# A change to a kernel

A Trainium2 kernel in raw Bass. Each change is traced through the code before it is run; then its result is given, and at the end why.

## The inputs

From the reference program:

~~~python
D_MODEL = 1024
BATCH = 1
SEQ = 2048
DEPTH = 1
HEAD_DIM = 64
N_HEADS_A = 8
N_KV_A = 2
N_HEADS_B = 8
D_A = N_HEADS_A * HEAD_DIM
D_KV_A = N_KV_A * HEAD_DIM
D_B = N_HEADS_B * HEAD_DIM
D_MIX = D_A + D_B
D_IN = D_A + 2 * D_KV_A + 3 * D_B
D_FF = 4 * D_MODEL
D_PLE = 256
GRID_W = 64
ROPE_THETA = 10000.0
ROPE_HALF = HEAD_DIM // 2
Q_BLOCK = 128
DILATED_PATTERNS = ((128, 1), (512, 4), (2048, 16))
N_BUCKETS = 32
MAX_DISTANCE = 1024
EPS = 1e-6
NEG_BIG = -1e30
kernel_name = "hymba_axial_gqa_dilated_swa_encoder_layer"
_drawn_inputs = setup_inputs
def setup_inputs(seed: int = 0) -> dict:
    key = jax.random.key(seed)
    ks = jax.random.split(key, 20)
    nrm = lambda k, shape, scale: jax.random.normal(k, shape, jnp.float32) * scale
    gain = lambda k, shape: 1.0 + 0.05 * jax.random.normal(k, shape, jnp.float32)
    return {
        "x": nrm(ks[0], (BATCH, SEQ, D_MODEL), 1.0),
        "p": nrm(ks[1], (DEPTH, BATCH, SEQ, D_PLE), 1.0),
        "w_in": nrm(ks[2], (DEPTH, D_MODEL, D_IN), D_MODEL ** -0.5),
        "g_attn_pre": gain(ks[3], (DEPTH, D_MODEL)),
        "g_q": gain(ks[4], (DEPTH, HEAD_DIM)),
        "g_k": gain(ks[5], (DEPTH, HEAD_DIM)),
        "g_out_a": gain(ks[6], (DEPTH, D_A)),
        "g_out_b": gain(ks[7], (DEPTH, D_B)),
        "w_out": nrm(ks[8], (DEPTH, D_MIX, D_MODEL), D_MIX ** -0.5),
        "g_attn_post": gain(ks[9], (DEPTH, D_MODEL)),
        "rel_bias": nrm(ks[10], (N_BUCKETS, N_HEADS_B), 0.5),
        "g_mlp_pre": gain(ks[11], (DEPTH, D_MODEL)),
        "w_ff1": nrm(ks[12], (DEPTH, D_MODEL, D_FF), D_MODEL ** -0.5),
        "w_ff2": nrm(ks[13], (DEPTH, D_FF, D_MODEL), D_FF ** -0.5),
        "g_mlp_post": gain(ks[14], (DEPTH, D_MODEL)),
        "g_ple": gain(ks[15], (DEPTH, D_MODEL)),
        "w_ple_gate": nrm(ks[16], (DEPTH, D_MODEL, D_MODEL), D_MODEL ** -0.5),
        "w_ple_proj": nrm(ks[17], (DEPTH, D_PLE, D_MODEL), D_PLE ** -0.5),
    }
def setup_inputs(seed=0):
    import zlib
    import numpy as np
    out = dict(_drawn_inputs(seed))
    spreads = {}
    factors = {'g_ple': 23.875}
    for name, (base, spread) in spreads.items():
        noise = np.random.default_rng([zlib.crc32(name.encode()), seed]).standard_normal(out[name].shape)
        drawn = base * np.exp(spread * noise) if base else spread * noise
        out[name] = __import__('jax').numpy.asarray(drawn.astype(out[name].dtype))
    for name, factor in factors.items():
        out[name] = (out[name] * factor).astype(out[name].dtype)
    return out
~~~

## The kernel

This version passes the check below. Parts that the changes do not touch are left out, as marked.

~~~python
import math
from contextlib import ExitStack
import numpy as np
import concourse.bass as bass
from concourse import mybir
from concourse.alu_op_type import AluOpType as ALU
F32 = mybir.dt.float32
F32R = mybir.dt.float32r
ACT = mybir.ActivationFunctionType
AXX = mybir.AxisListType.X
P = 128
D = 1024
S = 2048
HD = 64
NHA, NKV, NHB = 8, 2, 8
D_AB = 512
# ... lines 17 to 19 left out
KD = D // P
BT = 512
TT = BT // P
NBLK = S // BT
RES = 4
SUB = S // RES
PAD = 16
EPS = 1e-6
# ... lines 28 to 33 stand in the diff
TABLE_W = OWN_W + 7 * (P + 2 * PAD)
ROWS_W = TABLE_W + 8 * P
PAIRS = ((0, 0), (0, 1), (1, 0))
class Kit:
    def __init__(self, nc, ctx, phase):
        self.nc, self.ctx, self.phase = nc, ctx, phase
    def sb(self, name, shape, dt=F32):
        return self.ctx.enter_context(self.nc.sbuf_tensor(f"{self.phase}_{name}", shape, dt))
    def banks(self, n=8):
        return [self.ctx.enter_context(self.nc.psum_tensor(f"{self.phase}_bank{i}", [P, BANK], F32)) for i in range(n)]
    def sem(self, name):
        return self.ctx.enter_context(self.nc.semaphore(f"{self.phase}_{name}"))
    def sems(self, name, n):
        return [self.sem(f"{name}{i}") for i in range(n)]
# ... lines 48 to 66 stand in the diff
        rstd = k.sb("rstd", [P, 2])
        xn = k.sb("xn", [P, 2, D])
        xT = [[k.sb(f"xT{u}{h}", [P, KD, BT], F32R) for h in range(2)] for u in range(2)]
# ... lines 70 to 87 stand in the diff
        tp_done, hi_done, lo_done = (k.sem(n) for n in ("tp_done", "hi_done", "lo_done"))
        w_in_dma = k.sems("w_dma", NRAW)
        w_hi, w_lo, w_used = k.sem("w_hi"), k.sem("w_lo"), k.sem("w_used")
        pool_step = k.sem("pool_step")
        acc_done, evicted = k.sem("acc_done"), k.sem("evicted")
        qs_free = k.sem("qs_free")
        ks_free = k.sem("ks_free")
        qo_ready, ko_ready = k.sem("qo_ready"), k.sem("ko_ready")
        st_out = k.sems("st_out", TT)
        qo_out, ko_out = k.sems("qo_out", 2), k.sems("ko_out", 2)
        pad_out = k.sem("pad_out")
        z_done = k.sem("z_done")
        dve = k.sem("dve")
        head_rstd, var_step = k.sem("head_rstd"), k.sem("var_step")
# ... lines 102 to 113 stand in the diff
            with sp.Fori(0, NBLK // 2) as it:
                for u in range(2):
                    b = it * 2 + u
                    sp.dma_start(rope_t[:, u, :, :], rope[bass.ds(b * BT, BT), :].rearrange("(t p) c -> p t c", p=P)
                                 ).then_inc(rope_in, 16)
                    for i in range(NCH):
                        c = NCH * u + i
                        sp.wait_ge(w_lo, it * (2 * NCH) + c + 1)
                        sp.dma_start(w_raw[:, c % NRAW, :], w_in[i]).then_inc(w_in_dma[c % NRAW], 16)
                        if i % 2 == 0 and i // 2 < TT:
# ... lines 124 to 129 stand in the diff
                                sp.dma_start(scr["qA"][bass.ds(b * BT + t * P, P), :], qo[:, t % 2, :]
                                             ).then_inc(qo_out[t % 2], 16)
                        if i == 6:
                            for t in range(TT):
                                sp.wait_ge(ko_ready, b * TT + t + 1)
                                sp.dma_start(scr["kA"][bass.ds(b * BT + t * P, P), :], ko[:, t % 2, :]
                                             ).then_inc(ko_out[t % 2], 16)
            for s in (*qo_out, *ko_out):
# ... lines 138 to 143 stand in the diff
            pool.memset(zrow[:], 0.0).then_inc(z_done, 1)
# ... lines 145 to 153 stand in the diff
                    slot, half = c % NRAW, c % NSPL
                    pool.wait_ge(w_in_dma[slot], it * (16 * 2 * NCH // NRAW) + 16 * (c // NRAW + 1))
                    prev, pu = (c - NSPL) % NCH, (c - NSPL) // NCH
                    if prev == NCH - 1 or GROUP_OF[prev + 1] != GROUP_OF[prev]:
                        pool.wait_ge(evicted, it * (2 * NG * TT) + NG * TT * pu + TT + TT * GROUP_OF[prev] + TT)
                    else:
                        pool.wait_ge(w_used, it * 8 + 4 * pu + [0, 3, 5, 7].index(prev) + 2)
                    pool.sem_inc(pool_step, 1)
                    pool.tensor_scalar(w_sp[0][:, half, :], w_raw[:, slot, :], 1.0, 0.0, ALU.mult, ALU.add
                                       ).then_inc(w_hi, 1)
                    pool.wait_ge(w_hi, it * (2 * NCH) + c + 1)
                    pool.tensor_tensor(w_sp[1][:, half, :], w_raw[:, slot, :], w_sp[0][:, half, :].bitcast(F32),
                                       ALU.subtract).then_inc(w_lo, 1)
        @block.tensor
        def _(pe):
            def turn(nb, t):
                pe.wait_ge(xn_done, nb * TT + t + 1)
                for half in range(2):
                    if not (isinstance(nb, int) and t == 0):
                        pe.wait_ge(lo_done, (nb * TT + t) * 2 + half - 1)
                    for j in range(4):
# ... lines 175 to 181 stand in the diff
                for u in range(2):
                    b = it * 2 + u
                    pe.wait_ge(lo_done, b * (2 * TT) + 2 * TT)
                    for i in range(NCH):
                        c = NCH * u + i
                        g = GROUP_OF[i]
                        n_k = 8 if g == 1 else 4
                        width = CH // n_k
                        k0 = 4 if i > 0 and GROUP_OF[i - 1] == g else 0
                        first, last = k0 == 0, k0 + n_k == KD
                        pe.wait_ge(w_lo, it * (2 * NCH) + NRAW + c + 1)
                        w = [h[:, c % NSPL, :].rearrange("p (k n) -> p k n", k=n_k) for h in w_sp]
                        for t in range(TT):
                            if first:
                                pe.wait_ge(evicted, b * (NG * TT) + TT * g + t + 1)
                            for kk in range(n_k):
                                for q, (a, m) in enumerate(PAIRS):
                                    mm = pe.matmul(acc[t][:, 0:width], xT[u][a][:, k0 + kk, t * P:(t + 1) * P],
                                                   w[m][:, kk, :], start=first and kk == 0 and q == 0,
                                                   stop=last and kk == n_k - 1 and q == 2)
                            if last:
                                mm.then_inc(acc_done, 1)
                        if not last:
# ... lines 205 to 215 stand in the diff
                for half in range(2):
# ... lines 217 to 251 stand in the diff
                                    act.activation(st[:, t, :], acc[t][:], ACT.Copy,
                                                   scale=HD ** -0.5 if g == 2 else 1.0).then_inc(evicted, 1)
                                    act.wait_ge(evicted, b * (NG * TT) + TT + TT * g + t + 1)
                                    if g == 4:
                                        act.dma_start(scr["vB"][bass.ds(b * BT + t * P + PAD, P), :], st[:, t, :]
                                                      ).then_inc(st_out[t], 16)
                                    else:
                                        rows = scr[("qB", "kB")[g - 2]][bass.ds(b * BT + t * P, P), :].rearrange(
                                            "p (h c d) -> p h c d", h=NHB, c=2)
                                        for twice in range(2):
# ... lines 262 to 269 stand in the diff
                ve.wait_ge(ssq_done, nb * TT + t + 1)
                a, z = t % 2, t % 2 + 1
                ve.tensor_scalar(ms[:, a:z], ssq[:, a:z], 1.0 / D, EPS, ALU.mult, ALU.add).then_inc(var_step, 1)
                ve.wait_ge(var_step, nb * TT + t + 1)
                ve.reciprocal(rec[:, a:z], ms[:, a:z]).then_inc(rec_done, 1)
                ve.wait_ge(rstd_done, nb * TT + t + 1)
                if not (isinstance(nb, int) and t < 2):
                    ve.wait_ge(tp_done, (nb * TT + t) * 2 - 2)
                ve.scalar_tensor_tensor(out=xn[:, a, :], in0=x_t[:, t, :], scalar=rstd[:, a:z], in1=g_row[:],
                                        op0=ALU.mult, op1=ALU.mult).then_inc(xn_done, 1)
            def lo_part(nb, t, par):
                for half in range(2):
                    at = (slice(None), slice(4 * half, 4 * half + 4), slice(t * P, (t + 1) * P))
# ... lines 283 to 341 stand in the diff
    NC = 2 * G
    NR = 4
    with ExitStack() as ctx:
        k = Kit(nc, ctx, "mixa")
        ident = k.sb("ident", [P, P])
        fold = k.sb("fold", [P, HD])
        k_raw = k.sb("k_raw", [P, NT, NKV * 2 * HD])
        v_raw = k.sb("v_raw", [P, NT, NKV * HD])
        kT = [[k.sb(f"kT{g}{h}", [P, S], F32R) for h in range(2)] for g in range(NKV)]
# ... lines 351 to 361 left out
        scale = k.sb("scale", [P, 2, 2, G])
# ... lines 363 to 368 left out
        turned = [ctx.enter_context(nc.psum_tensor(f"mixa_turned{i}", [P, BANK], F32)) for i in range(2)]
        out_acc = [ctx.enter_context(nc.psum_tensor(f"mixa_out_acc{i}", [P, BANK], F32)) for i in range(2)]
        turn_banks = [turned[0][:], turned[1][:]] + [score[:, i * BANK:(i + 1) * BANK] for i in range(4)]
        const_in, kv_in, q_dma = k.sem("const_in"), k.sem("kv_in"), k.sem("q_dma")
# ... lines 373 to 375 left out
        sc_done, nm_done, exp_done = (k.sem(n) for n in ("sc_done", "nm_done", "exp_done"))
        t_done, hi_done, lo_done, pv_done = (k.sem(n) for n in ("t_done", "hi_done", "lo_done", "pv_done"))
# ... lines 378 to 383 stand in the diff
        @block.sync
        def _(sp):
            sp.dma_start(ident[:], ident_d).then_inc(const_in, 16)
            sp.dma_start(fold[:], fold_d).then_inc(const_in, 16)
            sp.dma_start(q_in[:], scr["qA"][0:P, :]).then_inc(q_dma, 16)
            sp.dma_start(k_raw[:], scr["kA"].rearrange("(j p) c -> p j c", p=P)).then_inc(kv_in, 16)
            sp.dma_start(v_raw[:], scr["vA"].rearrange("(j p) c -> p j c", p=P)).then_inc(kv_in, 16)
            sp.wait_ge(qt_done, 2)
            sp.dma_start(q_in[:], scr["qA"][P:2 * P, :]).then_inc(q_dma, 16)
            def store(g, row, count):
                sp.wait_ge(y_done, count)
                sp.dma_start(scr["yA"][row, g * G * HD:(g + 1) * G * HD], y_st[:, g, :]).then_inc(y_out[g], 16)
            def one(it, tile):
                store(1, bass.ds(it * P, P), it * 2 + 1)
# ... lines 398 to 408 stand in the diff
        @block.gpsimd
        def _(pool):
# ... lines 411 to 414 left out
            pool.sem_inc(pv_done, 2)
            pool.sem_inc(lo_done, 2)
            pool.sem_inc(half_done, 1)
            for s in y_out:
                pool.sem_inc(s, 16)
            def merged(U, w):
# ... lines 421 to 425 left out
                pool.tensor_tensor(dscaled[:], den[:, w, :, :], scale[:, w, :, :], ALU.mult).then_inc(merge, 1)
                pool.wait_ge(merge, U * MERGE + 2)
                pool.tensor_tensor(dsum[:], dscaled[:, 0, :], dscaled[:, 1, :], ALU.add).then_inc(merge, 1)
                pool.wait_ge(recip_done, U + 1)
                pool.tensor_tensor(factor[:, w, :, :], scale[:, w, :, :], rden[:].unsqueeze(1).broadcast_to([P, 2, G]),
                                   ALU.mult).then_inc(merge, 1)
            def summed(count, slot, stored):
                pool.wait_ge(half_done, count * 2)
                pool.wait_ge(y_out[slot], stored)
                pool.tensor_tensor(y_st[:, slot, :], y_half[:, 0, :], y_half[:, 1, :], ALU.add).then_inc(y_done, 1)
# ... lines 436 to 442 left out
        def _(pe):
# ... lines 444 to 450 left out
            def scores(V, g, c):
# ... lines 452 to 456 left out
                for j in range(2):
                    kc = 2 * half + j
                    at = 2 * (c % 2) + j
# ... lines 460 to 529 left out
        def _(act):
# ... lines 531 to 533 left out
            def exponential(V, par, c):
                half, h = c // G, c % G
                act.wait_ge(nm_done, V * NC + c + 1)
                act.activation(prob[par][:, h, half * 2 * BANK:(half + 1) * 2 * BANK],
                               score[:, 2 * (c % 2) * BANK:2 * (c % 2 + 1) * BANK], ACT.Exp,
                               bias=nmax[:, par, half, h:h + 1], accum_out=den[:, par, half, h:h + 1]
# ... lines 540 to 554 left out
            with act.Fori(0, NT) as it:
                for w in range(2):
                    U = it * 2 + w
                    for s in range(NT):
                        act.wait_ge(t_done, U * NT + s + 1)
                        act.wait_ge(pv_done, U * NT + s + 1)
                        act.activation(pT[0][:, s % NR, :], turned[s % 2][:], ACT.Copy).then_inc(hi_done, 1)
# ... lines 562 to 565 left out
                        if s == 3:
                            sums_out(U - 1, 1)
                            act.wait_ge(merge, U * MERGE + 1)
                            act.activation(scale[:, w, :, :], below[:], ACT.Exp).then_inc(scale_done, 1)
# ... lines 570 to 575 left out
        def _(ve):
            def query_lo(V, g, bank):
                ve.wait_ge(qt_hi, V + 1)
                lower = qT[g][HD:P, :, :].rearrange("p h n -> p (h n)")
                ve.tensor_tensor(lower, bank[HD:P, :], lower.bitcast(F32), ALU.subtract).then_inc(qt_lo, 1)
            def maximum(V, par, c):
                ve.wait_ge(sc_done, V * NC + c + 1)
                ve.tensor_reduce(nmax[:, par, c // G, c % G:c % G + 1], score[:, 2 * (c % 2) * BANK:
                                                                             2 * (c % 2 + 1) * BANK],
                                 AXX, ALU.max, negate=True).then_inc(nm_done, 1)
# ... lines 586 to 593 left out
            for n in range(2 * NT // 4):
                at = slice((n % 4) * BANK, (n % 4 + 1) * BANK)
# ... lines 596 to 603 left out
            with ve.Fori(0, NT) as it:
                for w in range(2):
                    U = it * 2 + w
                    for s in range(NT):
# ... lines 608 to 615 left out
                        if s == 5:
                            output(U * 2 + 1, 1 - w, 1)
                            ve.wait_ge(merge, U * MERGE + 3)
                            ve.reciprocal(rden[:], dsum[:]).then_inc(recip_done, 1)
                        if s == 7:
                            query_lo(U + 2, w, out_acc[1])
                        if s == 13:
                            ve.wait_ge(merge, U * MERGE + 4)
# ... lines 624 to 671 stand in the diff
    VT = NU + RES
    SW = S + 2 * PAD
    SLOTS = 4
    with ExitStack() as ctx:
        k = Kit(nc, ctx, "mixb")
        ident = k.sb("ident", [P, P])
        fold = k.sb("fold", [P, HD])
# ... lines 679 to 700 left out
        const_in, set_done = k.sem("const_in"), k.sem("set_done")
# ... lines 702 to 708 left out
        y_out = k.sems("y_out", 2)
# ... lines 710 to 712 left out
        block = ctx.enter_context(nc.Block())
        @block.sync
        def _(sp):
# ... lines 716 to 757 left out
            def one(h, par, nxt):
                load_next(h, nxt)
                next_tables(h, par, nxt)
                store(h - 1, 1 - par)
# ... lines 762 to 774 left out
        def _(pool):
# ... lines 776 to 812 left out
        def _(pe):
            def prepare(h, m):
# ... lines 815 to 818 left out
                src = q_in if m < 4 else k_in
# ... lines 820 to 823 left out
            def scores(N, par, n):
# ... lines 825 to 833 left out
                at = BANK
# ... lines 835 to 1012 left out
def feed_phase(nc, x, w_tail, gains, g_out, g_mlp_pre, g_ple, pT_d, ident_d, scr, out):
# ... lines 1014 to 1029 left out
    with ExitStack() as ctx:
        k = Kit(nc, ctx, "feed")
        ident = k.sb("ident", [P, P])
        gate_in = k.sb("gate_in", [P, 3, KD])
        g_row = k.sb("g_row", [P, 2, D])
        y_in = k.sb("y_in", [P, D])
        xn = k.sb("xn", [P, 2, D])
        junk = k.sb("junk", [P, 2, D], mybir.dt.bfloat16)
        ssq = k.sb("ssq", [P, 12, 2])
# ... lines 1039 to 1050 left out
        bank = k.banks()
        acc, tp, fb = bank[0:4], bank[4:6], bank[6:8]
        const_in = k.sem("const_in")
        w_dma = k.sems("w_dma", NR4)
        w_hi, w_lo, w_used, pool_step = k.sem("w_hi"), k.sem("w_lo"), k.sem("w_used"), k.sem("pool_step")
        sp_step = k.sem("sp_step")
# ... lines 1057 to 1065 left out
        block = ctx.enter_context(nc.Block())
# ... lines 1067 to 1143 left out
        def _(pool):
            pool.sem_inc(f_mul, 2)
            pool.sem_inc(o_done, 2)
            pool.sem_inc(p_lo, 1)
            for s in out_dma:
                pool.sem_inc(s, 16)
            def split(C, slot, half, nth):
                pool.wait_ge(w_dma[slot], nth * 16)
                if not (isinstance(C, int) and C < NSPL):
                    pool.wait_ge(w_used, C)
                pool.sem_inc(pool_step, 1)
                pool.tensor_scalar(w_sp[0][:, half, :], w_raw[:, slot, :], 1.0, 0.0, ALU.mult, ALU.add).then_inc(w_hi, 1)
                pool.wait_ge(w_hi, C + 1)
                pool.tensor_tensor(w_sp[1][:, half, :], w_raw[:, slot, :], w_sp[0][:, half, :].bitcast(F32),
                                   ALU.subtract).then_inc(w_lo, 1)
            for C in range(NG1):
                split(C, C % NR4, C % NSPL, C // NR4 + 1)
            with pool.Fori(0, NBLK // 2) as it:
                for i in range(2 * NCHB):
                    split(it * (2 * NCHB) + (NG1 + i), i % NR4, i % NSPL,
                          it * (2 * NCHB // NR4) + (NG1 // NR4 + i // NR4 + 1))
# ... lines 1165 to 1257 left out
        def _(act):
# ... lines 1259 to 1283 left out
            def turned_hi(i, t, gain, dst):
                for half in range(2):
                    act.wait_ge(tp_done, i * 2 + half + 1)
                    for j in range(4):
                        kk = 4 * half + j
                        ins = act.activation(dst[0][:, kk, t * P:(t + 1) * P], tp[half][:, j * P:(j + 1) * P], ACT.Copy,
                                             scale=gate_in[:, gain, kk:kk + 1])
# ... lines 1291 to 1360 left out
        def _(ve):
# ... lines 1362 to 1367 left out
            def normed(i, slot, T, t, src, parts=1):
                ve.wait_ge(rt_done, i + 1)
                if not (isinstance(T, int) and T < 2):
                    ve.wait_ge(tp_done, T * 2 - 2)
                for part in range(parts):
                    at = slice(part * (D // parts), (part + 1) * (D // parts))
                    ins = ve.tensor_scalar(xn[:, t % 2, at], src[:, at], rstd[:, slot, part:part + 1], None, ALU.mult)
                ins.then_inc(xn_done, 1)
            def turned_lo(i, t, gain, dst):
                for half in range(2):
                    ve.wait_ge(hi_done, i * 2 + half + 1)
                    for j in range(4):
                        kk = 4 * half + j
                        at = (slice(None), kk, slice(t * P, (t + 1) * P))
                        ins = ve.scalar_tensor_tensor(out=dst[1][at], in0=tp[half][:, j * P:(j + 1) * P],
# ... lines 1383 to 1413 left out
            def body(b, u):
# ... lines 1415 to 1422 left out
                for i, c in enumerate(FF):
                    if c[0] == "f":
                        hidden(c[1], c[2])
                    elif c[1] > 0 and c[3] == 3:
                        for t in range(TT):
# ... lines 1428 to 1433 left out
                            at = total[:, t, c[2] * BANK:(c[2] + 1) * BANK]
                            ve.tensor_tensor(at, acc[t][:], at, ALU.add).then_inc(ev_dve, 1)
# ... lines 1436 to 1452 left out
                def outputs(n):
                    for t in range(TT):
# ... lines 1455 to 1457 left out
                        ve.tensor_tensor(fs[:, t % 2, :], fb[t % 2][:], rl[:, t % 2, :], ALU.mult).then_inc(prod_done, 1)
# ... lines 1459 to 1461 left out
                        at = total[:, t, n * BANK:(n + 1) * BANK]
                        ve.tensor_tensor(at, fs[:, t % 2, :], at, ALU.add).then_inc(o_done, 1)
# ... lines 1464 to 1475 left out
def rope_constants():
# ... lines 1477 to 1482 left out
    cos, sin = np.cos(ang), np.sin(ang)
    return np.concatenate([cos, cos, -sin, sin], -1).astype(np.float32)
def bias_constants():
    m = np.arange(2 * BANK) - (BANK - 1)
    onehot = np.zeros((32, 8, 2 * BANK), np.float32)
    log_count = np.full((8, 2 * BANK), NEG, np.float32)
    for v, diff in enumerate((-3, -2, -1, None, 1, 2, 3, 0)):
        if diff is None:
            continue
        rel = RES * m + diff
        dist = np.abs(rel)
        count = (dist <= 64) * 1 + ((dist <= 256) & (rel % 4 == 0)) + ((dist <= 1024) & (rel % 16 == 0))
        large = 8 + (np.log(np.maximum(dist, 8).astype(np.float32) / np.float32(8)) / np.float32(math.log(128.0))
                     * np.float32(8)).astype(np.int32)
        bucket = np.where(rel > 0, 16, 0) + np.where(dist < 8, dist, np.minimum(large, 15))
# ... lines 1498 to 1504 stand in the diff
    xo = x[0][order]
    w = w_in[0]
    by_tile = lambda g: g.reshape(KD, P).T
# ... lines 1508 to 1518 stand in the diff
        "rope": rope_constants(),
        "ident": np.eye(P, dtype=np.float32),
        "fold": np.concatenate([np.eye(HD, dtype=np.float32)] * 2, 0),
        "w_tail": np.concatenate(ff + [chunked(w_out[0], 2, BANK), gate[:4], ple[:1], gate[4:], ple[1:]], 0),
        "g_out": by_tile(np.concatenate([g_out_a[0], g_out_b[0]])),
        "g_mlp_pre": by_tile(g_mlp_pre[0]),
        "g_ple": by_tile(g_ple[0]),
        "g_attn_pre": g_attn_pre[0], "g_q": g_q[0], "g_k": g_k[0],
# ... lines 1527 to 1541 stand in the diff
    import numpy as _np
    import concourse.bacc as _bacc
# ... lines 1544 to 1555 left out
~~~

## The check

Each version is built for the chip and then run in the instruction-level simulator with its race detector on. The run must end, and the outputs must be finite and agree with the reference within bounds. A version can fail by a data race, a semaphore race, a deadlock, NaN or inf, wrong values, a read of memory that it has not written, or a refusal by the build. The simulator fills memory that was never written with NaN and refuses most reads of bytes that still belong to an earlier tile.

## Change 1, to the kernel above

~~~diff
--- before.py
+++ after.py
@@ -28,6 +28,7 @@
 NEG = -1e30
 BANK = 512
 CH = 2048
+NBIAS = 33
 NRAW, NSPL = 3, 2
 VL = 2 * BANK
 OWN_W = 7 * P
@@ -48,19 +49,23 @@
 def row_broadcast(row):
     n = row.shape[-1]
     return bass.AP(row.tensor, row.offset, [[0, P], [1, n]])
-def project_phase(nc, x, w_in, g_pre, g_q, g_k, rope, ident_d, scr):
-    STEPS = 10
+def project_phase(nc, x, w_in, g_pre, g_q, g_k, rope, ident_d, rel_bias, onehot, scr):
+    STEPS_1, STEPS = 4, 10
     NCH = 9
     NG = 5
     GROUP_OF = [0, 0, 1, 2, 2, 3, 3, 4, 4]
+    NORM_AT = {0: (0, 1), 3: (2,), 5: (3,)}
     with ExitStack() as ctx:
         k = Kit(nc, ctx, "proj")
         ident = k.sb("ident", [P, P])
         g_row = k.sb("g_row", [P, D])
         gq_row = k.sb("gq_row", [P, HD])
         gk_row = k.sb("gk_row", [P, HD])
+        rb = k.sb("rb", [NBIAS, NHB])
+        oh = k.sb("oh", [NBIAS, 2, BANK])
+        vec = k.sb("vec", [NHB, 2, BANK])
         x_t = k.sb("x_t", [P, TT, D])
-        junk = k.sb("junk", [P, D])
+        junk = k.sb("junk", [P, 2, D], mybir.dt.bfloat16)
         ssq = k.sb("ssq", [P, 2])
         ms = k.sb("ms", [P, 2])
         rec = k.sb("rec", [P, 2])
@@ -70,18 +75,21 @@
         w_raw = k.sb("w_raw", [P, NRAW, CH])
         w_sp = [k.sb(f"w_split{h}", [P, NSPL, CH], F32R) for h in range(2)]
         rope_t = k.sb("rope_t", [P, 2, TT, 2 * HD])
-        qs = k.sb("qs", [P, 2, D_AB])
-        ks = k.sb("ks", [P, 2, NKV * HD])
+        qs = k.sb("qs", [P, TT, D_AB])
+        ks = k.sb("ks", [P, TT, NKV * HD])
         st = k.sb("st", [P, TT, BANK])
         t1 = k.sb("t1", [P, D_AB])
         t2 = k.sb("t2", [P, D_AB])
-        hs = k.sb("hs", [P, 4, 8])
+        hs = k.sb("hs", [P, TT, 4, 8])
         qo = k.sb("qo", [P, 2, NHA * 2 * HD])
         ko = k.sb("ko", [P, 2, NKV * 2 * HD])
         zrow = k.sb("zrow", [PAD, D_AB])
         bank = k.banks()
-        acc, tp = bank[0:4], bank[4:6]
+        acc, tp, bias_bank = bank[0:4], bank[4:6], bank[6:8]
         const_in = k.sem("const_in")
+        oh_dma, bias_mm, vec_done = k.sem("oh_dma"), k.sem("bias_mm"), k.sem("vec_done")
+        bias_out = k.sems("bias_out", 2)
+        sp_step, act_step = k.sem("sp_step"), k.sem("act_step")
         x_in = k.sems("x_in", TT)
         rope_in = k.sem("rope_in")
         ssq_done, rec_done, rstd_done, xn_done = (k.sem(n) for n in ("ssq_done", "rec_done", "rstd_done", "xn_done"))
@@ -102,12 +110,14 @@
         block = ctx.enter_context(nc.Block())
         @block.sync
         def _(sp):
-            sp.dma_start(ident[:], ident_d).then_inc(const_in, 16)
-            sp.dma_start(g_row[:], row_broadcast(g_pre)).then_inc(const_in, 16)
+            for t in range(TT):
+                sp.dma_start(x_t[:, t, :], x[t * P:(t + 1) * P, :]).then_inc(x_in[t], 16)
+                if t == 0:
+                    sp.dma_start(ident[:], ident_d).then_inc(const_in, 16)
+                    sp.dma_start(g_row[:], row_broadcast(g_pre)).then_inc(const_in, 16)
             sp.dma_start(gq_row[:], row_broadcast(g_q)).then_inc(const_in, 16)
             sp.dma_start(gk_row[:], row_broadcast(g_k)).then_inc(const_in, 16)
-            for t in range(TT):
-                sp.dma_start(x_t[:, t, :], x[t * P:(t + 1) * P, :]).then_inc(x_in[t], 16)
+            sp.dma_start(rb[:], rel_bias).then_inc(const_in, 16)
             sp.wait_ge(z_done, 1)
             for row in (0, PAD + S):
                 sp.dma_start(scr["vB"][row:row + PAD, :], zrow[:]).then_inc(pad_out, 16)
@@ -124,6 +134,12 @@
                             t = i // 2
                             sp.wait_ge(xn_done, b * TT + t + 1)
                             sp.dma_start(x_t[:, t, :], x[bass.ds((b + 1) * BT + t * P, P), :]).then_inc(x_in[t], 16)
+                        if i % 2 == 0 and i // 2 < 4:
+                            j = i // 2
+                            sp.wait_ge(bias_mm, b * 4 + j + 1)
+                            sp.sem_inc(sp_step, 1)
+                            sp.dma_start(oh[:, j % 2, :], onehot[:, bass.ds((b * 4 + j) * BANK, BANK)]
+                                         ).then_inc(oh_dma, 16)
                         if i == 5:
                             for t in range(TT):
                                 sp.wait_ge(qo_ready, b * TT + t + 1)
@@ -138,6 +154,8 @@
                 sp.wait_ge(s, 16 * (2 * NBLK + 1))
             for s in st_out:
                 sp.wait_ge(s, 16 * (6 * NBLK + 1))
+            for s in bias_out:
+                sp.wait_ge(s, 16 * (2 * NBLK + 1))
             sp.wait_ge(pad_out, 32)
         @block.gpsimd
         def _(pool):
@@ -145,9 +163,11 @@
             pool.sem_inc(w_lo, NRAW)
             pool.sem_inc(w_used, 1)
             pool.sem_inc(evicted, TT)
-            pool.sem_inc(qs_free, 2)
-            pool.sem_inc(ks_free, 2)
-            for s in (*st_out, *qo_out, *ko_out):
+            pool.sem_inc(qs_free, TT)
+            pool.sem_inc(ks_free, TT)
+            pool.sem_inc(bias_mm, 2)
+            pool.sem_inc(vec_done, 2)
+            for s in (*bias_out, *st_out, *qo_out, *ko_out):
                 pool.sem_inc(s, 16)
             with pool.Fori(0, NBLK // 2) as it:
                 for c in range(2 * NCH):
@@ -175,7 +195,7 @@
                         kk = 4 * half + j
                         mm = pe.transpose(tp[half][:, j * P:(j + 1) * P], xn[:, t % 2, kk * P:(kk + 1) * P], ident[:])
                     mm.then_inc(tp_done, 1)
-            pe.wait_ge(const_in, 64)
+            pe.wait_ge(const_in, 80)
             for t in range(TT):
                 turn(0, t)
             with pe.Fori(0, NBLK // 2) as it:
@@ -205,11 +225,17 @@
                             mm.then_inc(w_used, 1)
                         if i % 2 == 1:
                             turn(b + 1, i // 2)
+                        elif i < 8:
+                            part = b * 4 + i // 2
+                            pe.wait_ge(oh_dma, part * 16 + 16)
+                            pe.wait_ge(vec_done, part + 1)
+                            pe.matmul(bias_bank[i // 2 % 2][0:NHB, :], rb[:], oh[:, i // 2 % 2, :], start=True, stop=True
+                                      ).then_inc(bias_mm, 1)
         @block.scalar
         def _(act):
             def squares(nb, t):
                 act.wait_ge(x_in[t], nb * 16 + 16)
-                act.activation(junk[:], x_t[:, t, :], ACT.Square, accum_out=ssq[:, t % 2:t % 2 + 1]).then_inc(ssq_done, 1)
+                act.activation(junk[:, t % 2, :], x_t[:, t, :], ACT.Square, accum_out=ssq[:, t % 2:t % 2 + 1]).then_inc(ssq_done, 1)
                 act.wait_ge(rec_done, nb * TT + t + 1)
                 act.activation(rstd[:, t % 2:t % 2 + 1], rec[:, t % 2:t % 2 + 1], ACT.Sqrt).then_inc(rstd_done, 1)
             def hi_part(nb, t, par):
@@ -217,35 +243,32 @@
                     act.wait_ge(tp_done, (nb * TT + t) * 2 + half + 1)
                     act.activation(xT[par][0][:, 4 * half:4 * half + 4, t * P:(t + 1) * P],
                                    tp[half][:].rearrange("p (k n) -> p k n", k=4), ACT.Copy).then_inc(hi_done, 1)
+            squares(0, 0)
             for t in range(TT):
-                squares(0, t)
+                if t < TT - 1:
+                    squares(0, t + 1)
                 hi_part(0, t, 0)
             with act.Fori(0, NBLK // 2) as it:
                 for u in range(2):
                     b = it * 2 + u
                     for i in range(NCH):
                         g = GROUP_OF[i]
-                        if i % 2 == 0 and i // 2 < TT:
-                            squares(b + 1, i // 2)
+                        for t in NORM_AT.get(i, ()):
+                            squares(b + 1, t)
                         if i == NCH - 1 or GROUP_OF[i + 1] != g:
                             for t in range(TT):
                                 act.wait_ge(acc_done, b * (NG * TT) + TT * g + t + 1)
                                 if g == 0:
                                     act.wait_ge(qs_free, b * TT + t + 1)
-                                    act.activation(qs[:, t % 2, :], acc[t][:], ACT.Copy).then_inc(evicted, 1)
-                                    act.wait_ge(dve, it * (STEPS * 4 * TT) + STEPS * (2 * TT * u + t) + 4)
-                                    act.activation(hs[:, 3, 0:NHA], hs[:, 2, 0:NHA], ACT.Sqrt, scale=1.0 / HD
-                                                   ).then_inc(head_rstd, 1)
+                                    act.activation(qs[:, t, :], acc[t][:], ACT.Copy).then_inc(evicted, 1)
                                 elif g == 1:
                                     act.wait_ge(ks_free, b * TT + t + 1)
                                     act.wait_ge(st_out[t], b * 96 + 16)
                                     act.activation(st[:, t, 0:P], acc[t][:, P:2 * P], ACT.Copy)
-                                    act.activation(ks[:, t % 2, :], acc[t][:, 0:P], ACT.Copy).then_inc(evicted, 1)
+                                    act.activation(ks[:, t, :], acc[t][:, 0:P], ACT.Copy).then_inc(evicted, 1)
                                     act.wait_ge(evicted, b * (NG * TT) + TT + TT * g + t + 1)
                                     act.dma_start(scr["vA"][bass.ds(b * BT + t * P, P), :], st[:, t, 0:P]
                                                   ).then_inc(st_out[t], 16)
-                                    act.wait_ge(dve, it * (STEPS * 4 * TT) + STEPS * (2 * TT * u + TT + t) + 4)
-                                    act.activation(hs[:, 3, 0:NKV], hs[:, 2, 0:NKV], ACT.Sqrt).then_inc(head_rstd, 1)
                                 else:
                                     m = g - 1
                                     act.wait_ge(st_out[t], b * 96 + 32 * m)
@@ -262,8 +285,24 @@
                                             act.dma_start(rows[:, :, twice, :],
                                                           st[:, t, :].rearrange("p (h d) -> p h d", h=NHB)
                                                           ).then_inc(st_out[t], 16)
+                            if g <= 1:
+                                for t in range(TT):
+                                    n = (NHA, NKV)[g]
+                                    act.wait_ge(dve, it * (STEPS * 4 * TT) + STEPS * TT * (2 * u + g) + STEPS_1 * (t + 1))
+                                    act.activation(hs[:, t, 3, 0:n], hs[:, t, 2, 0:n], ACT.Sqrt,
+                                                   scale=(1.0 / HD, 1.0)[g]).then_inc(head_rstd, 1)
                         if i % 2 == 1:
                             hi_part(b + 1, i // 2, 1 - u)
+                        elif i < 8:
+                            part = b * 4 + i // 2
+                            act.wait_ge(bias_mm, part + 3)
+                            act.wait_ge(bias_out[i // 2 % 2], b * 32 + 16 * (i // 4 + 1))
+                            act.activation(vec[:, i // 2 % 2, :], bias_bank[i // 2 % 2][0:NHB, :], ACT.Copy
+                                           ).then_inc(vec_done, 1)
+                            act.wait_ge(vec_done, part + 3)
+                            act.sem_inc(act_step, 1)
+                            act.dma_start(scr["bias"][:, bass.ds(part * BANK, BANK)], vec[:, i // 2 % 2, :]
+                                          ).then_inc(bias_out[i // 2 % 2], 16)
         @block.vector
         def _(ve):
             def normed(nb, t):
@@ -283,59 +322,74 @@
                     ve.wait_ge(hi_done, (nb * TT + t) * 2 + half + 1)
                     ve.tensor_tensor(xT[par][1][at], tp[half][:].rearrange("p (k n) -> p k n", k=4),
                                      xT[par][0][at].bitcast(F32), ALU.subtract).then_inc(lo_done, 1)
+            def stepper(first):
+                done = [0]
+                def then(ins, wait=True):
+                    done[0] += 1
+                    ins.then_inc(dve, 1)
+                    if wait:
+                        ve.wait_ge(dve, first + done[0])
+                return then
+            def head_squares(it, u, t, q):
+                n, src = (NHA, qs) if q else (NKV, ks)
+                g = 0 if q else 1
+                b = it * 2 + u
+                then = stepper(it * (STEPS * 4 * TT) + (STEPS * TT * (2 * u + g) + STEPS_1 * t))
+                x_h, y1 = src[:, t, :].rearrange("p (h d) -> p h d", h=n), t1[:, 0:n * HD].rearrange(
+                    "p (h d) -> p h d", h=n)
+                ve.wait_ge(evicted, b * (NG * TT) + TT + TT * g + t + 1)
+                then(ve.tensor_tensor(y1, x_h, x_h, ALU.mult))
+                then(ve.tensor_reduce(hs[:, t, 0, 0:n], y1, AXX, ALU.add))
+                then(ve.tensor_scalar(hs[:, t, 1, 0:n], hs[:, t, 0, 0:n], 1.0 / HD, EPS, ALU.mult, ALU.add))
+                then(ve.reciprocal(hs[:, t, 2, 0:n], hs[:, t, 1, 0:n]), False)
             def rotated(it, u, t, q):
                 n, src, g_h, dst = (NHA, qs, gq_row, qo) if q else (NKV, ks, gk_row, ko)
+                g = 0 if q else 1
                 b = it * 2 + u
-                base = STEPS * (2 * TT * u + (0 if q else TT) + t)
-                done = [0]
-                def then(ins):
-                    done[0] += 1
-                    ins.then_inc(dve, 1)
-                    ve.wait_ge(dve, it * (STEPS * 4 * TT) + base + done[0])
+                then = stepper(it * (STEPS * 4 * TT) + (STEPS * TT * (2 * u + g) + STEPS_1 * TT + (STEPS - STEPS_1) * t))
                 heads = lambda a: a.rearrange("p (h d) -> p h d", h=n)
-                x_h, y1, y2 = heads(src[:, t % 2, :]), heads(t1[:, 0:n * HD]), heads(t2[:, 0:n * HD])
+                x_h, y1, y2 = heads(src[:, t, :]), heads(t1[:, 0:n * HD]), heads(t2[:, 0:n * HD])
                 cos = rope_t[:, u, t:t + 1, 0:HD].broadcast_to([P, n, HD])
                 sin = rope_t[:, u, t:t + 1, HD:2 * HD]
                 g_all = g_h[:].unsqueeze(1).broadcast_to([P, n, HD])
-                ve.wait_ge(evicted, b * (NG * TT) + TT + (0 if q else TT) + t + 1)
-                then(ve.tensor_tensor(y1, x_h, x_h, ALU.mult))
-                then(ve.tensor_reduce(hs[:, 0, 0:n], y1, AXX, ALU.add))
-                then(ve.tensor_scalar(hs[:, 1, 0:n], hs[:, 0, 0:n], 1.0 / HD, EPS, ALU.mult, ALU.add))
-                then(ve.reciprocal(hs[:, 2, 0:n], hs[:, 1, 0:n]))
                 ve.wait_ge(head_rstd, b * (2 * TT) + (0 if q else TT) + t + 1)
-                then(ve.tensor_tensor(y1, x_h, hs[:, 3, 0:n].unsqueeze(2).broadcast_to([P, n, HD]), ALU.mult))
+                then(ve.tensor_tensor(y1, x_h, hs[:, t, 3, 0:n].unsqueeze(2).broadcast_to([P, n, HD]), ALU.mult))
                 ve.sem_inc(qs_free if q else ks_free, 1)
                 then(ve.tensor_tensor(y2, y1, g_all, ALU.mult))
                 if t == 0 and q:
                     ve.wait_ge(rope_in, b * 16 + 16)
-                ve.tensor_tensor(y1, y2, cos, ALU.mult).then_inc(dve, 1)
+                then(ve.tensor_tensor(y1, y2, cos, ALU.mult), False)
                 half = HD // 2
                 o1 = dst[:, t % 2, :].rearrange("p (h c d) -> p h c d", h=n, c=2)
                 ve.wait_ge((qo_out if q else ko_out)[t % 2], b * 32 + 16 * (t // 2 + 1))
-                ve.tensor_tensor(o1[:, :, 1, 0:half], y2[:, :, half:HD], sin[:, :, 0:half].broadcast_to([P, n, half]),
-                                 ALU.mult).then_inc(dve, 1)
-                done[0] += 2
+                then(ve.tensor_tensor(o1[:, :, 1, 0:half], y2[:, :, half:HD],
+                                      sin[:, :, 0:half].broadcast_to([P, n, half]), ALU.mult), False)
                 then(ve.tensor_tensor(o1[:, :, 1, half:HD], y2[:, :, 0:half],
                                       sin[:, :, half:HD].broadcast_to([P, n, half]), ALU.mult))
                 then(ve.tensor_tensor(o1[:, :, 0, :], y1, o1[:, :, 1, :], ALU.add))
-                assert done[0] == STEPS
                 ve.tensor_copy(o1[:, :, 1, :], o1[:, :, 0, :]).then_inc(qo_ready if q else ko_ready, 1)
-            ve.wait_ge(const_in, 64)
+            ve.wait_ge(const_in, 80)
+            normed(0, 0)
             for t in range(TT):
-                normed(0, t)
+                if t < TT - 1:
+                    normed(0, t + 1)
                 lo_part(0, t, 0)
             with ve.Fori(0, NBLK // 2) as it:
                 for u in range(2):
                     b = it * 2 + u
                     for i in range(NCH):
                         g = GROUP_OF[i]
-                        if i % 2 == 0 and i // 2 < TT:
-                            normed(b + 1, i // 2)
-                        if g <= 1 and GROUP_OF[i + 1] != g:
+                        for t in NORM_AT.get(i, ()):
+                            normed(b + 1, t)
+                        heads_at = g <= 1 and GROUP_OF[i + 1] != g
+                        if heads_at:
+                            for t in range(TT):
+                                head_squares(it, u, t, g == 0)
+                        if i % 2 == 1:
+                            lo_part(b + 1, i // 2, 1 - u)
+                        if heads_at:
                             for t in range(TT):
                                 rotated(it, u, t, g == 0)
-                        if i % 2 == 1:
-                            lo_part(b + 1, i // 2, 1 - u)
 def mixer_a_phase(nc, ident_d, fold_d, scr):
     NT = S // P
     G = NHA // NKV
@@ -378,6 +432,7 @@
         row_done, merge, scale_done, recip_done = k.sem("row_done"), k.sem("merge"), k.sem("scale_done"), k.sem("recip_done")
         o_done, fold_done, half_done, y_done = (k.sem(n) for n in ("o_done", "fold_done", "half_done", "y_done"))
         y_out = k.sems("y_out", 2)
+        rows_out = k.sem("rows_out")
         set_done = k.sem("set_done")
         MERGE = 4
         block = ctx.enter_context(nc.Block())
@@ -398,11 +453,22 @@
                 store(0, bass.ds(it * P + P, P), it * 2 + 2)
                 sp.wait_ge(qt_done, it * 2 + 4)
                 sp.dma_start(q_in[:], scr["qA"][tile, :]).then_inc(q_dma, 16)
-            with sp.Fori(0, NT - 2) as it:
+            def bias_rows(h):
+                a, to = scr["bias"][bass.ds(h, 1), :], scr["table"][bass.ds(h, 1), :, :].rearrange("h p n -> (h p) n")
+                sp.dma_start(to[:, 0:OWN_W + P], bass.AP(a.tensor, a.offset + 7 * VL, [[0, P], [1, OWN_W + P]])
+                             ).then_inc(rows_out, 16)
+                sp.dma_start(to[:, OWN_W + P:ROWS_W].rearrange("p (v n) -> p v n", v=7),
+                             bass.AP(a.tensor, a.offset + BANK - PAD - P, [[0, P], [VL, 7], [1, P + 2 * PAD + P]])
+                             ).then_inc(rows_out, 16)
+            with sp.Fori(0, NHB) as it:
+                one(it, bass.ds(it * P + 2 * P, P))
+                bias_rows(it)
+            with sp.Fori(NHB, NT - 2) as it:
                 one(it, bass.ds(it * P + 2 * P, P))
             one(NT - 2, slice(0, P))
             one(NT - 1, slice(0, P))
             store(1, slice(NT * P, NT * P + P), 2 * NT + 1)
+            sp.wait_ge(rows_out, 32 * NHB)
             sp.wait_ge(y_out[0], 16 * (NT + 1))
             sp.wait_ge(y_out[1], 16 * (NT + 2))
             sp.wait_ge(q_dma, 16 * (NT + 2))
@@ -624,48 +690,6 @@
                             ve.wait_ge(y_done, U + 1)
                             output(U * 2 + 2, w, 0)
             output(4 * NT + 1, 1, 1)
-def bias_phase(nc, rel_bias, onehot, log_count, scr):
-    NV = 8 * 2 * BANK
-    with ExitStack() as ctx:
-        k = Kit(nc, ctx, "bias")
-        rb = k.sb("rb", [32, NHB])
-        oh = k.sb("oh", [32, NV])
-        lc = k.sb("lc", [NHB, NV])
-        vec = k.sb("vec", [NHB, NV])
-        bank = k.banks()
-        loaded, mm_done, vec_done, stored = (k.sem(n) for n in ("loaded", "mm_done", "vec_done", "stored"))
-        block = ctx.enter_context(nc.Block())
-        @block.sync
-        def _(sp):
-            sp.dma_start(rb[:], rel_bias).then_inc(loaded, 16)
-            sp.dma_start(oh[:], onehot).then_inc(loaded, 16)
-            sp.dma_start(lc[:], bass.AP(log_count.tensor, log_count.offset, [[0, NHB], [1, NV]])).then_inc(loaded, 16)
-            sp.wait_ge(vec_done, NV // BANK)
-            sp.dma_start(scr["bias"], vec[:]).then_inc(stored, 16)
-            sp.wait_ge(stored, 16)
-            for h in range(NHB):
-                a, to = scr["bias"][h:h + 1, :], scr["table"][h]
-                sp.dma_start(to[:, 0:OWN_W + P], bass.AP(a.tensor, a.offset + 7 * VL, [[0, P], [1, OWN_W + P]])
-                             ).then_inc(stored, 16)
-                sp.dma_start(to[:, OWN_W + P:ROWS_W].rearrange("p (v n) -> p v n", v=7),
-                             bass.AP(a.tensor, a.offset + BANK - PAD - P, [[0, P], [VL, 7], [1, P + 2 * PAD + P]])
-                             ).then_inc(stored, 16)
-            sp.wait_ge(stored, 16 + 32 * NHB)
-        @block.tensor
-        def _(pe):
-            pe.wait_ge(loaded, 48)
-            for n in range(NV // BANK):
-                if n >= 8:
-                    pe.wait_ge(vec_done, n - 7)
-                pe.matmul(bank[n % 8][0:NHB, :], rb[:], oh[:, n * BANK:(n + 1) * BANK], start=True, stop=True
-                          ).then_inc(mm_done, 1)
-        @block.vector
-        def _(ve):
-            ve.wait_ge(loaded, 48)
-            for n in range(NV // BANK):
-                at = slice(n * BANK, (n + 1) * BANK)
-                ve.wait_ge(mm_done, n + 1)
-                ve.tensor_tensor(vec[:, at], bank[n % 8][0:NHB, :], lc[:, at], ALU.add).then_inc(vec_done, 1)
 def mixer_b_phase(nc, ident_d, fold_d, scr):
     NU = 16
     NK = 8
@@ -1498,7 +1522,7 @@
         held = count > 0
         log_count[v, held] = np.log(count[held].astype(np.float64))
         onehot[bucket[held], v, np.flatnonzero(held)] = 1.0
-    return onehot.reshape(32, -1), log_count.reshape(-1)
+    return np.concatenate([onehot.reshape(32, -1), log_count.reshape(1, -1)], 0)
 def lay_out(x, p, w_in, g_attn_pre, g_q, g_k, g_out_a, g_out_b, w_out, g_attn_post, rel_bias,
             g_mlp_pre, w_ff1, w_ff2, g_mlp_post, g_ple, w_ple_gate, w_ple_proj):
     order = token_order()
@@ -1508,11 +1532,9 @@
     ff = [a for g in range(0, D_FF, D) for a in (chunked(w_ff1[0][:, g:g + D], KD, P),
                                                   chunked(w_ff2[0][g:g + D], 2, BANK))]
     gate, ple = chunked(w_ple_gate[0], 2, BANK), chunked(w_ple_proj[0], 2, BANK)
-    onehot, log_count = bias_constants()
     return {
-        "rel_bias": rel_bias,
-        "onehot": onehot,
-        "log_count": log_count,
+        "rel_bias": np.concatenate([rel_bias, np.ones((1, NHB), np.float32)], 0),
+        "onehot": bias_constants(),
         "x": np.concatenate([xo, xo[:BT]], 0),
         "w_in": np.concatenate([chunked(w[:, 0:512], 4, 512), chunked(w[:, 512:768], 8, 256),
                                 chunked(w[:, 768:], 4, 512)], 0),
@@ -1527,15 +1549,14 @@
         "g_attn_post": g_attn_post[0], "g_mlp_post": g_mlp_post[0],
         "pT": p[0, 0][order].T,
     }
-def layer(nc, rel_bias, onehot, log_count, x, w_in, rope, ident, fold, w_tail, g_out, g_mlp_pre, g_ple,
+def layer(nc, rel_bias, onehot, x, w_in, rope, ident, fold, w_tail, g_out, g_mlp_pre, g_ple,
           g_attn_pre, g_q, g_k, g_attn_post, g_mlp_post, pT, out):
     shapes = {"qA": (S, NHA * 2 * HD), "kA": (S, NKV * 2 * HD), "vA": (S, NKV * HD), "qB": (S, 2 * D_AB), "kB": (S, 2 * D_AB),
               "vB": (S + 2 * PAD, D_AB), "bias": (8, 8 * 2 * BANK), "table": (NHB, P, ROWS_W),
               "yA": (S + P, D_AB), "yB": (S, D_AB), "h2": (BT, D)}
     scr = {n: nc.dram_tensor(f"scr_{n}", shape, F32, kind="Internal").ap() for n, shape in shapes.items()}
-    project_phase(nc, x, w_in, g_attn_pre, g_q, g_k, rope, ident, scr)
+    project_phase(nc, x, w_in, g_attn_pre, g_q, g_k, rope, ident, rel_bias, onehot, scr)
     mixer_a_phase(nc, ident, fold, scr)
-    bias_phase(nc, rel_bias, onehot, log_count, scr)
     mixer_b_phase(nc, ident, fold, scr)
     feed_phase(nc, x, w_tail, (g_attn_post, g_mlp_post), g_out, g_mlp_pre, g_ple, pT, ident, scr, out)
 def kernel(**inputs):
~~~

### Trace

1. Hunks in order.
 - `NBIAS = 33`; `project_phase` gains `rel_bias, onehot`, `STEPS_1`, `NORM_AT`.
 - Buffers: new `rb`, `oh` (2 slots), `vec` (2 slots); `junk` becomes bf16 with 2 slots; `qs`, `ks`, `hs` are per `t`; `bias_bank = bank[6:8]`.
 - Semaphores: `oh_dma` (one), `bias_mm`, `vec_done`, `bias_out` (two), `sp_step`, `act_step`.
 - SP: x loads come first, `rb` joins `const_in` (80), bias chunk loads are added, and there are final waits on `bias_out`.
 - Pool: pre-increments of 4 on `qs_free`/`ks_free`, 2 on `bias_mm` and `vec_done`, 16 on `bias_out`.
 - PE: the bias matmul after even chunks below 8.
 - ACT: `squares` moved ahead, head square roots batched, bias evacuation and store.
 - VE: `rotated` split into `head_squares` and `rotated`, with `lo_part` between.
 - Mixer A: `bias_rows` and `rows_out`, loop split at 8. `bias_phase` removed; the host appends `log_count` as row 33.

2. Space in the project phase, in bytes per partition: ident 512, g_row 4096, gq/gk 512, rb 32, oh 4096, vec 4096, x_t 16384, junk 4096, xn 8192, xT 65536, w_raw 24576, w_split 32768, rope 4096, qs 8192, ks 2048, st 8192, t1 and t2 4096, hs 512, qo 8192, ko 2048, zrow 2048. With a few small statistics this is about 204,400, against roughly 208 KiB (212,992). It fits. PSUM uses banks 0 to 7 once each.

3. Constants. `const_in` gets ident, g_row, gq, gk and rb: 5 × 16 = 80, and both waiters take the full total. Closed by `pe.wait_ge(const_in, 80)`.

4. `dve` counts. A group owns 40: four `head_squares` of 4 make 16, and four `rotated` of 6 (scale, gain, cos, two sin products, add) make 24. ACT waits for `40*(2u+g) + 4(t+1)`, which is the reciprocal of tile t. The reciprocal has no wait of its own, but the next `then` with a wait counts past it. `t1` is rewritten for t+1 only after the reduce of t was waited for. `hs` slot 3 for g = 1 is written after VE has passed g = 0's `rotated`. These agree.

5. Could the moved norms deadlock? At i = 0, `normed(b+1,1)` needs `tp_done` for T-2, the last turn of the previous block. At i = 3, `normed(b+1,2)` needs turn (b+1,0), issued by PE at i = 1. At i = 5, tile 3 needs turn (b+1,1), from PE i = 3. ACT `squares(b+1,1)` at i = 0 needs SP's i = 2 load. For u = 1 that needs `w_lo >= 12`, so nine real splits, the last needing the eviction of chunk 6 in the previous block, which ACT has already done. Tiles 2 and 3 need SP i = 4 and i = 6, and the latter follows `qo_ready`, produced by VE at i = 1. VE at i = 1 runs `lo_part` before `rotated`; it needs ACT's `hi_part`, which follows only square roots fed by `head_squares`. No cycle.

6. Bias counts. 8·2·512 / 512 = 16 parts, four per block. SP waits `bias_mm >= part+1` over a pre-increment of 2, so matmul part-2 is done before its `oh` slot is rewritten. PE waits `vec_done >= part+1`, so the bank slot of part-2 is evacuated. ACT waits `bias_mm >= part+3`, that matmul. `bias_out` waits are 16, 16, 32, 32 in block 0 and the end wait is 144 = 16 + 8·16. The pool increments precede PE's and ACT's first ones, because PE's first matmul needs `vec_done >= 1`, which only the pool can supply. These close.

7. Can the wait `pe.wait_ge(oh_dma, part * 16 + 16)` be met by a different load? Both slots signal the one semaphore `oh_dma`.
 - SP at i = 0 passes `bias_mm >= 1` on the pre-increment and starts part 0 into `oh[:,0]`.
 - At i = 1 it waits `w_lo >= 2`; the pre-increment is 3, so it passes.
 - At i = 2 it waits `w_lo >= 3` (pre-increment again), then `xn_done >= 2`, which depends on x tiles and constants only, then `bias_mm >= 2`, again the pre-increment. It then starts part 1 into `oh[:,1]`.
 - Nothing in that chain depends on part 0 having arrived. The PE wait for part 0 is `oh_dma >= 16`, with up to 32 increments from two transfers able to be outstanding.

8. Does another order close step 7? The Trainium skill's page "DMA: Bandwidth & Descriptors" states that completion is not FIFO per issuing engine, and that two DMAs in flight sharing a semaphore can pass the wait before the first has fully landed. Being both on SP is therefore no order. The passing loads use one semaphore per slot (`w_in_dma[c % NRAW]`, `x_in[t]`, `qo_out[t % 2]`), or wait for a total. `rope_in` has one transfer outstanding, since SP's i = 5 wait on `qo_ready` follows VE's wait on it.

9. A middle trip, block 1, part 5 at i = 2: `bias_mm >= 6` means four real matmuls, parts 0 to 3. Part 4's load, issued at i = 0, may be unfinished. `w_lo >= 12` reaches only the previous block's chunk 8. Part 15 in block 3: `bias_mm >= 16` gives matmuls 0 to 13, and part 14 may be outstanding. The `qo_ready` waits at i = 5 reach PE's i = 1 work, not its i = 4 bias matmul. The overlap is permitted throughout.

10. Consequence: the PE can be released on `oh_dma >= 16` by a mixture of parts 0 and 1, then read `oh[:,0]` unlanded. The wait itself is ambiguous before any value is wrong.

11. Remaining places. The bias store has two semaphores and is waited for before the phase ends, so `scr["bias"]` is written before `bias_rows` reads it. `rows_out` waits for 32·8 = 256, the total of 16 copies of 16. Row reads reach at most 368 + 6·1024 + 303 = 6815 and 7168 + 1023 = 8191, inside 8192. The value is rel_bias plus 1 × log_count through fp32 matmul with K = 33, legal on partitions 0 to 32, and NEG stays finite. `bass.AP(a.tensor, a.offset + ...)` on a register-held `h` depends on how the builder holds the offset, which the printed lines do not show.

12. Weighing: steady buffers, `dve` counts and the moved norms hold. The fault met first is the shared `oh_dma`: its first wait in block 0 can be satisfied by either of two unordered loads. The forecast is a semaphore race; the same lines would also give a data race on `oh`, but the ambiguous wait comes first. The doubt is whether the simulator treats transfers on one queue as ordered.

Verdict before the run: it fails with a semaphore race (chance of passing: 27 in 100).

### Result

The version failed with a semaphore race.

~~~text
SemaphoreRace: PE (I-759) waits for semaphore $101 proj_oh_dma >= 16, which can be met by SP (I-104) (incremented it to 16) and also by SP (I-129) (incremented it to 32): on hardware the wait may pass after either.
~~~

## Trying a fix

Step 7 found this fault. SP's I-104 and I-129 are likely the loads of parts 0 and 1; either can lift `proj_oh_dma` to the 16 that PE's I-759 awaits. A repair can give each slot of `oh` its own semaphore and count.

~~~diff
--- before.py
+++ after.py
@@ -88,5 +88,5 @@
         acc, tp, bias_bank = bank[0:4], bank[4:6], bank[6:8]
         const_in = k.sem("const_in")
-        oh_dma, bias_mm, vec_done = k.sem("oh_dma"), k.sem("bias_mm"), k.sem("vec_done")
+        oh_dma, bias_mm, vec_done = k.sems("oh_dma", 2), k.sem("bias_mm"), k.sem("vec_done")
         bias_out = k.sems("bias_out", 2)
         sp_step, act_step = k.sem("sp_step"), k.sem("act_step")
@@ -140,5 +140,5 @@
                             sp.sem_inc(sp_step, 1)
                             sp.dma_start(oh[:, j % 2, :], onehot[:, bass.ds((b * 4 + j) * BANK, BANK)]
-                                         ).then_inc(oh_dma, 16)
+                                         ).then_inc(oh_dma[j % 2], 16)
                         if i == 5:
                             for t in range(TT):
@@ -228,5 +228,5 @@
                         elif i < 8:
                             part = b * 4 + i // 2
-                            pe.wait_ge(oh_dma, part * 16 + 16)
+                            pe.wait_ge(oh_dma[i // 2 % 2], b * 32 + 16 * (i // 4 + 1))
                             pe.wait_ge(vec_done, part + 1)
                             pe.matmul(bias_bank[i // 2 % 2][0:NHB, :], rb[:], oh[:, i // 2 % 2, :], start=True, stop=True
~~~

Each slot gets two loads a block, so PE waits for 16, 16, 32, 32 in block 0 and 32 more per block. SP reloads a slot only after `bias_mm` shows matmul part-2, which itself waited for that slot's previous load, so one transfer per semaphore is outstanding. One extra semaphore is needed and no buffer space. The remaining risk is a later fault, in the row copies of `bias_rows` or in the values, that this race hid. Chance of passing: 84 in 100.

The patched version passed the check.

The run confirms that a semaphore per slot closes the race, and that the row copies of `bias_rows` and the values that the forecast feared pass the check; the patched version was not run on a chip. The patch cures the fault and adds no order beyond what the slots need: the loads of two neighbouring parts may still overlap, and nothing of the change is given up.

## Why change 1 failed

The rule that decides the case is on the Trainium skill's page "DMA: Bandwidth & Descriptors": a semaphore belongs to one in-flight slot, not to a stream, because a running total does not tell which transfer has landed. Before the change the removed `bias_phase` loaded the whole of `oh` once and waited for the total, `loaded` 48, so no load could stand in for another.

On a chip, PE could read `oh[:, 0, :]` before it has landed, giving wrong bias rows.

The trace in hindsight. The verdict was right, and by the real cause. Steps 7 and 8 decided it, and their argument holds. Step 8 is wrong in one word: it lists `qo_out[t % 2]` among the loads, but that semaphore counts the stores from `qo`.

Step 11 is false in one number: "368 + 6·1024 + 303 = 6815". The innermost count is `P + 2 * PAD + P` = 288, so the last offset is 287 and the sum is 6799, still inside 8192.

Step 12's doubt, "whether the simulator treats transfers on one queue as ordered", is settled for this wait: it does not take them to complete in order. Step 11's open point, a `bass.AP` offset built from a register-held `h`, is settled for the build and the simulator by the patched version, which keeps those lines. The data race on `oh` that step 12 names would come from the same shared semaphore, and the run of the patched version reports none.

To carry over. Where DMAs share one semaphore, count how many of them the gates let into flight. If a wait takes less than the total of those, and an increment that it does not count is ordered neither after the wait nor after the increments that it counts, give each slot its own semaphore.
